# A change to a kernel

A Trainium2 kernel in raw Bass. Each change is traced through the code before it is run; then its result is given, and at the end why.

## The inputs

From the reference program:

~~~python
D_MODEL = 1024
BATCH = 1
SEQ = 1024
DEPTH = 1
DEC_BATCH = 1
DEC_SEQ = 1024
PAST_LEN = 128
GRID_W = 64
D_ATTN = D_MODEL // 2
HEAD_DIM = 64
N_Q_HEADS = D_ATTN // HEAD_DIM
N_KV_HEADS = 2
Q_PER_KV = N_Q_HEADS // N_KV_HEADS
KV_WIDTH = N_KV_HEADS * HEAD_DIM
Q_BLOCK = 128
ROPE_THETA = 10000.0
ROPE_SECTION = HEAD_DIM // 2
QK_EPS = 1e-6
D_LRU = D_MODEL - D_ATTN
N_LRU_HEADS = 8
LRU_HEAD_DIM = D_LRU // N_LRU_HEADS
CONV_WIDTH = 4
CONV_LEFT = CONV_WIDTH // 2
LRU_C = 8.0
D_MIX = D_ATTN + D_LRU
D_IN_PROJ = D_ATTN + 2 * KV_WIDTH + 2 * D_LRU
N_GROUPS = 4
EXPERTS_PER_GROUP = 4
N_EXPERTS = N_GROUPS * EXPERTS_PER_GROUP
TOP_K = 2
D_EXPERT = 256
LN_EPS = 1e-5
DEEPNORM_ALPHA = (2.0 * DEPTH) ** 0.25
DEEPNORM_BETA = (8.0 * DEPTH) ** -0.25
kernel_name = 'hymba_rglru_axial_gqa_hmoe_encoder'
~~~

The reference program's inputs, by name, type and shape:

~~~text
x_prompt: float32 [1, 1024, 1024]
x_sample: float32 [1, 1024, 1024]
ln_in_g: float32 [1024]
ln_in_b: float32 [1024]
w_in: float32 [1, 1024, 1792]
conv_w: float32 [1, 4, 512]
conv_b: float32 [1, 512]
lru_wa: float32 [1, 2, 8, 64, 64]
lru_ba: float32 [1, 2, 8, 64]
lru_wx: float32 [1, 2, 8, 64, 64]
lru_bx: float32 [1, 2, 8, 64]
lru_lambda: float32 [1, 2, 512]
q_norm_g: float32 [1, 64]
k_norm_g: float32 [1, 64]
attn_out_g: float32 [1, 512]
lru_out_g: float32 [1, 512]
w_out: float32 [1, 1024, 1024]
ln1_g: float32 [1, 1024]
ln1_b: float32 [1, 1024]
router_wg: float32 [1, 1024, 4]
router_bg: float32 [1, 4]
router_we: float32 [1, 1024, 4, 4]
router_be: float32 [1, 4, 4]
exp_w1: float32 [1, 16, 1024, 256]
exp_w3: float32 [1, 16, 1024, 256]
exp_w2: float32 [1, 16, 256, 1024]
ln2_g: float32 [1, 1024]
ln2_b: float32 [1, 1024]
~~~

## The kernel

This version passes the check below. Parts that the changes do not touch are left out, as marked.

~~~python
import math
from contextlib import ExitStack, contextmanager
import concourse.bass as bass
from concourse import mybir
F32 = mybir.dt.float32
BF16 = mybir.dt.bfloat16
F32R = mybir.dt.float32r
I32 = mybir.dt.int32
U32 = mybir.dt.uint32
ALU = mybir.AluOpType
ACT = mybir.ActivationFunctionType
AX = mybir.AxisListType.X
P = 128
D = 1024
KD = D // P
SEQS = 2
SEQ = 1024
T = SEQS * SEQ
NT = T // P
TPS = SEQ // P
CH = 256
NC = T // CH
CPS = SEQ // CH
HD = 64
NQ = 8
NKV = 2
NH = NQ + NKV
QW = NQ * HD
KVW = NKV * HD
QKVW = QW + 2 * KVW
QKW = QW + KVW
LW = 512
FT = LW // P
# ... lines 34 to 37 left out
NE = G * E_IN_G
DE = 256
KE = DE // P
RW = G + NE
NQW = QKVW + RW
DW = D + RW
# ... lines 44 to 54 left out
    def __init__(self, eng, sem, done=0):
        self.eng, self.sem, self.done, self.n = eng, sem, done, 0
# ... lines 57 to 81 left out
def build(nc, x, ln_in_g, ln_in_b, w_in, conv_w, conv_b, lru_wa, lru_ba, lru_wx, lru_bx, lru_lambda,
          q_norm_g, k_norm_g, attn_out_g, lru_out_g, w_out, ln1_g, ln1_b, router_wg, router_bg,
          router_we, router_be, exp_w1, exp_w3, exp_w2, ln2_g, ln2_b, rope, out):
    h_dram = nc.dram_tensor("h_dram", (T, DW), F32, kind="Internal").ap()
    ht_hi_dram = nc.dram_tensor("ht_hi_dram", (NT, P, KD * P), F32, kind="Internal").ap()
    ht_lo_dram = nc.dram_tensor("ht_lo_dram", (NT, P, KD * P), F32, kind="Internal").ap()
    q_dram = nc.dram_tensor("q_dram", (NT, P, NQ * P), F32, kind="Internal").ap()
    h1_dram = nc.dram_tensor("h1_dram", (T + P, D + NE), F32, kind="Internal").ap()
    sum_dram = nc.dram_tensor("sum_dram", (T + P, D), F32, kind="Internal").ap()
    xc_dram = nc.dram_tensor("xc_dram", (FT, P, T), F32, kind="Internal").ap()
    y_dram = nc.dram_tensor("y_dram", (FT, P, T), F32, kind="Internal").ap()
    lru_dram = nc.dram_tensor("lru_dram", (FT, P, T), F32, kind="Internal").ap()
    with ExitStack() as whole:
        sb = lambda n, s, d=F32: whole.enter_context(nc.sbuf_tensor(n, s, d))
        ident = sb("ident", [P, P])
        identr = sb("identr", [P, P], F32R)
        logits = sb("logits", [P, NT, RW])
        with ExitStack() as kept:
            sb = lambda n, s, d=F32: kept.enter_context(nc.sbuf_tensor(n, s, d))
            k_hi = sb("k_hi", [P, NKV, T], F32R)
            k_lo = sb("k_lo", [P, NKV, T], F32R)
            v_all = sb("v_all", [P, NT, KVW])
# ... lines 104 to 109 stand in the diff
                with nc.sbuf_tensor("ln_in_g_b", [P, KD * QKVW + D], F32) as hi_room:
                    pass
                wq_hi = sb("wq_hi", [P, KD, NQW], F32R)
                hr = sb("h_router", [P, NT, RW])
                k_st = [sb("k_st0", [P, 2, NKV, 2, HD], F32R)]
                used = KD * NQW + NT * RW + 2 * KVW * 2
                sb("hi_end", [P, KD * QKVW + D - used])
                with nc.sbuf_tensor("wl_raw", [P, KD, 2 * FT * P], F32) as wl_raw:
# ... lines 118 to 123 stand in the diff
                qk_g = sb("qk_g_b", [P, 2, HD])
                qk_small = [sb(n, [P, 2, NH]) for n in ("ss", "ms", "tmp_qk", "rs")]
                used = 2 * FT * CH + FT + KD * NQW + 2 * KVW * 2 + 2 * HD + 4 * 2 * NH
                sb("lo_end", [P, KD * 2 * FT * P + D - used])
                ln_rows = (hi_room[:, KD * QKVW:], lo_room[:, KD * 2 * FT * P:])
                lru_rows = [sb(n, [P, *shape, FT]) for n, shape in
                            (("lam_t", [2]), ("conv_w_t", [TAPS]), ("conv_b_t", []), ("gate_b", [4]))]
                quarter_decay = sb("quarter_decay", [P, 2, FT])
                nhalf_decay = sb("nhalf_decay", [P, 2, FT])
                project_xy(nc, x, ln_in_g, ln_in_b, w_in, ident, identr, xc_dram, y_dram, k_hi, k_lo, v_all, wq_raw, wq_hi, wl_raw, wq_lo,
                           spare, h_dram, ht_hi_dram, ht_lo_dram, (conv_w, conv_b, lru_ba, lru_bx, lru_lambda), lru_rows,
# ... lines 135 to 142 stand in the diff
        tile_expert = sb("tile_expert", [P, MT + 1], I32)
        split_at = sb("split_at", [P, MT], I32)
        pair_live = sb("pair_live", [P, MT // 2], I32)
        last_tile = sb("last_tile", [P, 1], I32)
        tables = (lists, tile_expert, split_at, pair_live, last_tile)
        with ExitStack() as kept:
            sb = lambda n, s, d=F32: kept.enter_context(nc.sbuf_tensor(n, s, d))
            up_w = [sb(n, [P, 2, KD, 2 * DE], d) for n, d in (("up_raw", F32), ("up_hi", F32R), ("up_lo", F32R))]
            down_w = [sb(n, [P, 2, KE, D], d) for n, d in (("down_raw", F32), ("down_hi", F32R), ("down_lo", F32R))]
            route(nc, logits, *tables, h1_dram, exp_w1, exp_w3, exp_w2, up_w, down_w)
            with semaphores(nc, "s_") as sem:
# ... lines 154 to 156 left out
                experts(nc, exp_w1, exp_w3, exp_w2, up_w, down_w, ident, *tables, h1_dram, sum_dram,
# ... lines 158 to 160 left out
def semaphores(nc, prefix):
    held = []
    def sem(name):
        held.append(nc.alloc_semaphore(prefix + name))
        return held[-1]
    yield sem
    nc.clear_and_free_semaphores(held)
    nc.all_engine_barrier()
def row(ap, n):
    return ap.rearrange("(o n) -> o n", o=1).broadcast_to([P, n])
def project_xy(nc, x, ln_g, ln_b, w_in, ident, identr, xc_dram, y_dram, k_hi, k_lo, v_all, wq_raw, wq_hi, raw, wq_lo,
               spare, h_dram, ht_hi_dram, ht_lo_dram, lru_vectors, lru_rows, quarter_decay, nhalf_decay,
               router, r_w, w_r, ln_rows):
    with ExitStack() as ctx:
        sb = lambda n, s, d=F32: ctx.enter_context(nc.sbuf_tensor(n, s, d))
        ps = lambda n, s, d=F32: ctx.enter_context(nc.psum_tensor(n, s, d))
        sem = ctx.enter_context(semaphores(nc, "a_"))
# ... lines 178 to 245 left out
        def _(sp):
# ... lines 247 to 251 left out
            for b in range(NB):
                if b == 0:
                    sp.dma_start(g_b[:], row(ln_g, D)).then_inc(ln_sem, 16)
                    sp.dma_start(b_b[:], row(ln_b, D)).then_inc(ln_sem, 16)
# ... lines 256 to 273 left out
        def _(pool):
            pool.memset(ident[:], 0.0).then_inc(id_sem, 1)
# ... lines 276 to 317 left out
        def _(act):
            def split(b):
                cols = slice(b * BW, (b + 1) * BW)
                act.wait_ge(w_in_sem[b], 16)
                act.activation(w_hi[:, :, cols], raw[:, :, cols], ACT.Copy).then_inc(hi_made, 1)
# ... lines 323 to 327 left out
            def turn(c):
                u = c % 2
                for j in range(2):
# ... lines 331 to 335 left out
                    act.activation(t_hi[u][:, j], tps[j][:], ACT.Copy).then_inc(hi_done, 1)
                    act.wait_ge(h_done, t + 1)
                    act.dma_start(h_dram[t * P:(t + 1) * P, 0:D], ht[j]).then_inc(h_stored[j], 16)
            def store_turned(c):
# ... lines 340 to 343 left out
                act.dma_start(tiles(ht_hi_dram), halves(k_hi)).then_inc(t_stored[u], 16)
                act.wait_ge(lo_done, 2 * c + 2)
                act.dma_start(tiles(ht_lo_dram), halves(k_lo)).then_inc(t_stored[u], 16)
            def evict(c, f):
                n = NF * c + f
                if f < FT:
# ... lines 350 to 352 left out
                    act.activation(xw[:, f, HALO:HALO + CH], acc[f % ACCS][:, 0:CH], ACT.Copy).then_inc(acc_free, 1)
# ... lines 354 to 375 left out
            def store_conv(c):
                a, b = span(c)
                first = c * CH - 1
# ... lines 379 to 389 left out
            for c in range(NC):
                for f in range(NF):
# ... lines 392 to 406 left out
                    if c == NC - 1 and f < FT:
                        for k in (2 * f, 2 * f + 1):
# ... lines 409 to 412 left out
                            act.activation(wq_hi[:, k, 0:QKVW], wq_raw[:, k, 0:QKVW], ACT.Copy).then_inc(wq_made, 1)
                        if f == FT - 1:
                            act.wait_ge(router_made, 2)
                            act.activation(wq_hi[:, :, QKVW:], r_w[:, :, 0, :], ACT.Copy).then_inc(wq_made, 1)
                if c == 3:
                    act.wait_ge(mag_done, 1)
                    act.activation(e[:], mag[:], ACT.Exp, scale=-1.0).then_inc(e_done, 1)
# ... lines 420 to 426 left out
        def _(dve):
            link = Chain(dve, dve_link)
            dve.wait_ge(id_sem, 2)
            dve.tensor_copy(identr[:], ident[:]).then_inc(id_sem, 1)
# ... lines 431 to 550 left out
def load_router(nc, sp, router_wg, router_we, ln1_g, ln1_b, r_w, ln1_cols, loaded):
    with nc.allow_non_contiguous_dma("router columns and small per-feature vectors"):
        sp.dma_start(r_w[:, :, 0, 0:G], router_wg[0].rearrange("(k p) g -> p k g", p=P)).then_inc(loaded, 16)
        sp.dma_start(r_w[:, :, 0, G:RW], router_we[0].rearrange("(k p) g e -> p k (g e)", p=P)).then_inc(loaded, 16)
        for n, src in enumerate((ln1_g, ln1_b)):
            sp.dma_start(ln1_cols[:, n, :], src[0].rearrange("(k p) -> p k", p=P)).then_inc(loaded, 16)
def load_lru_rows(nc, sp, lru_ba, lru_bx, lru_lambda, lam, gb, loaded):
    with nc.allow_non_contiguous_dma("small per-feature vectors"):
        sp.dma_start(lam[:], lru_lambda[0].rearrange("d (f p) -> p d f", p=P)).then_inc(loaded, 16)
        for n, src in enumerate((lru_ba, lru_bx)):
            for d in range(2):
                sp.dma_start(gb[:, 2 * d + n], src[0, d].rearrange("h i -> (h i)").rearrange("(f p) -> p f", p=P))\
# ... lines 563 to 569 stand in the diff
        sem = ctx.enter_context(semaphores(nc, "b_"))
        SUMS = 800
        UNITS = [(s, f) for s in range(SEQS) for f in range(FT)]
        NU = len(UNITS)
        TILES = [NT - 1, NT - 2] + list(range(NT - 2))
        turned_last = lambda t: [v[:, 1, :].rearrange("p (j k n) -> p j k n", j=2, k=KD)[:, t % 2] for v in (k_hi, k_lo)]
        GROUPS = [[0]] + [[2 * g - 1, 2 * g] for g in range(1, NU)] + [[NT - 1]]
        NG = 4
        GH = 2 * NG
        hr, k_st, g_b, (ss, ms, tmp, rs), wo_late = small_rooms
        gtab = sb("rope_gain", [P, 2, TPS, 2, HD])
        with nc.sbuf_tensor("w_out_rows", [P, 4 * D], F32) as c_room:
# ... lines 582 to 596 left out
        q_t = room(NQ * P).bitcast(F32R).rearrange("p (h t) -> p h t", h=NQ)
# ... lines 598 to 601 left out
        warm = sb("tanh_warm", [P, 1])
# ... lines 603 to 637 left out
        q_stored = sem("q_stored")
# ... lines 639 to 649 left out
        scans_done = sem("scans_done")
# ... lines 651 to 653 left out
        ones_made = sem("ones_made_b")
# ... lines 655 to 666 left out
        def _(sp):
            def load_c(t):
# ... lines 669 to 671 left out
                for dst, src in ((c_hi, ht_hi_dram), (c_lo, ht_lo_dram)):
                    sp.dma_start(dst[u][:].rearrange("p k t -> p (k t)").bitcast(F32), src[TILES[t]]).then_inc(c_in[u], 16)
# ... lines 674 to 686 left out
            def store(n):
                sp.wait_ge(out_done, n + 1)
                sp.dma_start(unit(lru_dram, n), ys[:]).then_inc(lru_stored, 16)
            load_x(0)
            sp.dma_start(g_b[:, 0, :], row(q_g[0], HD)).then_inc(rows_in, 16)
            sp.dma_start(g_b[:, 1, :], row(k_g[0], HD)).then_inc(rows_in, 16)
# ... lines 693 to 703 left out
            for g in range(1, len(GROUPS)):
# ... lines 705 to 711 left out
                if g == NU - 1:
                    for n, (a, b) in enumerate(WO_LOADS):
# ... lines 714 to 716 left out
                        elif b <= 4:
                            sp.wait_ge(gates_done, GH * NU)
# ... lines 719 to 722 left out
                    store(NU - 2)
# ... lines 724 to 728 left out
                    load_y(NU - 1)
                    continue
                if g == NU:
# ... lines 732 to 737 stand in the diff
            sp.wait_ge(lru_stored, 16 * NU)
            sp.wait_ge(hr_stored, 16)
        @block.tensor
        def _(pe):
            def sums(n, out, first=SUMS):
                pe.wait_ge(ones_made, 1)
                pe.wait_ge(squared, n + 1)
                for c in range(TPS):
                    last = pe.matmul(out[:, first + c:first + c + 1], r[n % 2][:, 1, c * P:(c + 1) * P], ones[:, 0:1],
                                     start=True, stop=True)
                return last
            def front(t, unit=None):
                u = t % 2
                c = (c_hi[u], c_lo[u]) if t >= 2 else turned_last(TILES[t])
# ... lines 752 to 761 left out
            def turn_w(n):
# ... lines 763 to 766 left out
                if n < 2:
                    pe.wait_ge(sig_done, GH * NU)
# ... lines 769 to 829 left out
            for n in range(UNITS_W):
# ... lines 831 to 837 left out
                if n == 5:
                    pe.wait_ge(v_done, NT)
                    sums(NU - 2, pj[1]).then_inc(last_sums, 1)
                if n == 9:
                    turn_r(0)
                if n == 14:
                    sums(NU - 1, pj[1], SUMS + TPS).then_inc(last_sums, 1)
            turn_r(1)
        @block.scalar
        def _(act):
# ... lines 848 to 852 left out
            def square(t, unit=None):
# ... lines 854 to 861 left out
                act.activation(xr[u], pj[u][:, 0:QKW], ACT.Copy).then_inc(copied, 1)
                if unit is not None:
                    keep_sums(unit, u)
                act.activation(hr[:, TILES[t], :], pj[u][:, QKVW:NQW], ACT.Copy).then_inc(hr_done, 1)
                act.activation(v_all[:, TILES[t], :], pj[u][:, QKW:QKVW], ACT.Copy).then_inc(v_done, 1)
# ... lines 867 to 875 left out
            def evict_q(t):
                if 0 < t < NT - 1:
                    act.wait_ge(q_stored, 16 * t)
                for part in range(2):
                    use = 3 * t + part
                    act.wait_ge(tr_done, use + 1)
                    act.activation(q_rows(t)[:, 4 * part:4 * part + 4], tr[use % 2][:].bitcast(F32), ACT.Copy).then_inc(tr_free, 1)
            def evict_k(t):
                act.wait_ge(tr_free, 3 * t + 2)
                act.dma_start(q_dram[TILES[t]], q_rows(t).rearrange("p h t -> p (h t)").bitcast(F32)).then_inc(q_stored, 16)
# ... lines 886 to 891 left out
            def read_w(n):
# ... lines 893 to 895 left out
                act.activation(wo_t[n % 2][:, 0:512], gp[n % 2][:], ACT.Copy).then_inc(wo_read, 1)
            def read_r(half):
                act.wait_ge(wo_times, UNITS_W // 2 * (half + 1))
                if half == 0:
                    act.wait_ge(product_done, NU)
                act.activation(th[0:RW, half, 0:512], pj[0][0:RW, half * 512:(half + 1) * 512], ACT.Copy).then_inc(wr_read, 1)
            def tanh_table():
                act.wait_ge(ones_made, 1)
                act.activation(warm[:], ones[:, 0:1], ACT.Tanh)
            def gate_tanhs(n, pair):
# ... lines 906 to 908 left out
                if of_input and n:
                    act.wait_ge(scans_done, n)
# ... lines 911 to 916 left out
            def decays(n):
# ... lines 918 to 926 left out
                for d in range(2):
                    nhalf = nhalf_decay[:, d, f:f + 1]
                    act.activation(a[:, d], a[:, d], ACT.Exp, bias=nhalf, scale=nhalf).then_inc(da_done, 1)
# ... lines 930 to 986 left out
            act.wait_ge(q_stored, 16 * NT)
        @block.vector
        def _(dve):
# ... lines 990 to 1002 left out
            def scans(n):
# ... lines 1004 to 1006 left out
                dve.tensor_tensor_scan(a[:, 1, ::-1], a[:, 1, ::-1], i[:, 1, ::-1], 0.0, ALU.mult, ALU.add)\
                   .then_inc(scans_done, 1)
            def output(n):
                h = r[n % 2]
                dve.wait_ge(scans_done, n + 1)
# ... lines 1012 to 1025 left out
            def normed(t):
                u = t % 2
                dve.wait_ge(copied, t + 1)
                dve.tensor_tensor(by_head(xr[u]), by_head(xr[u]),
                                  rs[:, u].unsqueeze(2).broadcast_to([P, NH, HD]), ALU.mult).then_inc(xr_done, 1)
# ... lines 1031 to 1044 left out
            dve.memset(ones[:], 1.0).then_inc(ones_made, 1)
# ... lines 1046 to 1065 left out
        def _(pool):
# ... lines 1067 to 1081 left out
            def swap(t):
# ... lines 1083 to 1087 left out
                for kind, a, b in KINDS:
# ... lines 1089 to 1091 left out
                    for f in range(2):
                        last = pool.tensor_tensor(b5[:, :, :, f, :], x5[:, :, :, 1 - f, :],
                                                  s5[:, :, :, f, :].broadcast_to([P, b - a, 2, HD // 4]), ALU.mult)
                last.then_inc(b_done, 1)
            def split(t):
# ... lines 1097 to 1099 left out
                pool.tensor_tensor(q_st[u][:, :, 1, :], rows[:, 0:NQ, :], q_st[u][:, :, 0, :].bitcast(F32), ALU.subtract)
                pool.tensor_tensor(k_st[u][:, 1], rows[:, NQ:NH, :].unsqueeze(2).broadcast_to([P, NKV, 2, HD]),
                                   k_st[u][:, 0].bitcast(F32), ALU.subtract).then_inc(lo_done, 1)
            for g, group in enumerate(GROUPS):
                for t in GROUPS[g - 1] if g else []:
                    split(t)
                for t in group:
                    swap(t)
            split(NT - 1)
# ... lines 1109 to 1115 stand in the diff
        ps = lambda n, s, d=F32: ctx.enter_context(nc.psum_tensor("d_" + n, s, d))
        sem = ctx.enter_context(semaphores(nc, "d_"))
        GQ = NQ // NKV
# ... lines 1119 to 1124 stand in the diff
        out_g = sb("out_g", [P, KD])
        g_b = sb("ln1_g_b", [P, D])
        b_b = sb("ln1_b_b", [P, D])
        rb_b = sb("router_b", [P, RW])
# ... lines 1129 to 1153 stand in the diff
        hb = sb("h_tile", [P, DW])
        s_t = [sb(f"s_tile{u}", [P, DW]) for u in range(2)]
        h1 = sb("h1_tile", [P, D])
        stats = sb("stats1", [P, 12])
# ... lines 1158 to 1160 left out
        s_ps = [ps(f"s_ps{j}", [P, SEQ]) for j in range(2)]
# ... lines 1162 to 1168 left out
        raw_in = [sem(f"wo_raw_loaded{j}") for j in range(2)]
        ones_made = sem("ones_made")
        vh_made = sem("v_hi_made")
        vl_made = sem("v_lo_made")
# ... lines 1173 to 1179 stand in the diff
        tr_done = [sem(f"probs_transposed{c}") for c in range(2)]
        pth_done = [sem(f"probs_t_hi_done{c}") for c in range(2)]
        ptl_done = [sem(f"probs_t_lo_done{c}") for c in range(2)]
# ... lines 1183 to 1215 left out
        def run_heads(eng, first, head, aux):
            def tile(t, u, s, post=True, late=True, is_last=False):
                for h in range(NQ):
                    nxt = [(t, u, i) if i < NQ else None if is_last else (t + 1, 1 - u, i - NQ) for i in (h + 1, h + 2)]
                    head(t, u, s, h, nxt, post, lambda: aux(t, u, h, post, late))
            first()
            tile(0, 0, 0, post=False, late=False)
            tile(1, 1, 0, late=False)
            for s in range(SEQS):
                with eng.Fori(max(1, s * TPS // 2), min((s + 1) * TPS // 2, NT // 2 - 1)) as n:
                    tile(2 * n, 0, s)
                    tile(2 * n + 1, 1, s)
            tile(NT - 2, 0, SEQS - 1)
            tile(NT - 1, 1, SEQS - 1, is_last=True)
        @block.sync
        def _(sp):
            def load_q(t, u):
                sp.dma_start(q_t[u][:].rearrange("p h t -> p (h t)").bitcast(F32),
                             q_dram[bass.ds(t, 1)].rearrange("o p n -> (o p) n")).then_inc(q_in[u], 16)
            def load_h(t):
                sp.dma_start(hb[:], h_dram[bass.ds(t * P, P), :]).then_inc(h_in, 16)
            def load_y(t):
                sp.dma_start(yt[:], lru_dram[:, :, bass.ds(t * P, P)].rearrange("f p t -> p f t")).then_inc(y_in, 16)
            def store_h1(t):
                sp.wait_ge(h1_done, 2 * t + 2)
# ... lines 1241 to 1248 stand in the diff
                for k in range(2):
                    sp.dma_start(raw[k], w_out[0, k * P:(k + 1) * P, :]).then_inc(raw_in[k], 16)
                load_y(0)
            sp.dma_start(rb_b[:, 0:G], row(router_bg[0], G)).then_inc(rows_in, 16)
            sp.dma_start(rb_b[:, G:RW], row(router_be[0].rearrange("g e -> (g e)"), NE)).then_inc(rows_in, 16)
            sp.dma_start(g_b[:], row(ln_g[0], D)).then_inc(rows_in, 16)
            sp.dma_start(b_b[:], row(ln_b[0], D)).then_inc(rows_in, 16)
            load_h(0)
            for k in range(2, KD):
                sp.wait_ge(lo_made, k - 1)
                sp.dma_start(raw[k % 2], w_out[0, k * P:(k + 1) * P, :]).then_inc(raw_in[k % 2], 16)
            sp.wait_ge(yl_done, 1)
            load_y(1)
            def during(t, u, late=True, is_last=False):
                if not is_last:
                    sp.wait_ge(s_done, NQ * t)
# ... lines 1265 to 1267 left out
                sp.wait_ge(m_free, NQ * t + 5)
# ... lines 1269 to 1279 left out
            for dst in (h1_dram, sum_dram):
                sp.dma_start(dst[T:T + P, 0:D], h1[:]).then_inc(h1_stored, 16)
            sp.wait_ge(last_h1, 2)
            for dst in (h1_dram, sum_dram):
                sp.dma_start(dst[T - P:T, 0:D], s_t[1][:, 0:D]).then_inc(h1_stored, 16)
# ... lines 1285 to 1291 stand in the diff
                for c in range(2):
                    out = s_ps[h % 2][:, c * 512:(c + 1) * 512]
                    keys = bass.ds((t // TPS) * SEQ + c * 512, 512)
                    pe.matmul(out, q_t[u][:, h, :], k_hi[:, h // GQ, keys], start=True, stop=False)
                    last = pe.matmul(out, q_t[u][:, h, :], k_lo[:, h // GQ, keys], start=False, stop=True)
                last.then_inc(s_done, 1)
            def head(t, u, s, h, nxt, post, beside):
                n = NQ * t + h
                pe.wait_ge(p_done, n + 1)
                for c in range(2):
                    need(pe, ptl_done[c], n)
                    for j in range(HALF):
                        k = c * HALF + j
                        last = pe.transpose(pt_ps[c][:, j, :], pr[h % 2][:, k * P:(k + 1) * P], ident[:])
# ... lines 1306 to 1321 left out
            def turn_back(t, i):
                pe.wait_ge(ots_done, PAIRS * t + i + 1)
                need(pe, back_free, PAIRS * t + i)
                for e in range(2):
                    last = pe.transpose(ot_ps[:, BACK + e * P:BACK + (e + 1) * P], ot[:, e * P:(e + 1) * P], ident[:])
                last.then_inc(back_done, 1)
            def project_to(out, first_k, cut):
                lo, hi = CUTS[cut]
                for k in range(FT):
                    kk = first_k + k
                    last = three_pass(pe, out[:, 0:hi - lo], (m_hi[:, kk, :], m_lo[:, kk, :]),
                                      (w_hi[:, kk, lo:hi], w_lo[:, kk, lo:hi]), k == 0, k == FT - 1)
                return last
            def project(first_k, cut):
                project_to(m_ps[:], first_k, cut).then_inc(m_done, 1)
            def turn_o():
                for k in range(FT):
# ... lines 1339 to 1344 stand in the diff
                last.then_inc(rows_done, 1)
            def aux(t, u, h, post, late):
                if h == 0 and post:
                    turn_back(t - 1, PAIRS - 1)
# ... lines 1349 to 1352 left out
                need(pe, m_free, NQ * t + h)
# ... lines 1354 to 1364 left out
                if h == 1:
                    pe.wait_ge(on_act, (PAIRS - 1) * t)
# ... lines 1367 to 1370 left out
                if h in (3, 5, 6):
                    project(0, (3, 5, 6).index(h))
            run_heads(pe, lambda: (scores(0, 0, 0), scores(0, 0, 1)), head, aux)
            pe.wait_ge(m_free, NQ * NT)
            pe.wait_ge(yl_done, NT)
            project_to(last_out[0], FT, 0).then_inc(lru_proj, 1)
            turn_back(NT - 1, PAIRS - 1)
            project_to(last_out[1], FT, 1).then_inc(lru_proj, 1)
            pe.wait_ge(on_act, (PAIRS - 1) * NT)
            pe.wait_ge(on_dve, NT)
            turn_o()
            project_to(last_out[2], FT, 2).then_inc(lru_proj, 1)
            pe.wait_ge(m_free, NQ * NT + 1)
            for cut in range(3):
                project_to(last_out[3 + cut], 0, cut).then_inc(attn_proj, 1)
# ... lines 1386 to 1392 stand in the diff
                need(act, tr_done[1], n - 1)
                act.activation(pr[h % 2][:], s_ps[h % 2][:], ACT.Exp, bias=nm[:, u, h:h + 1],
                               accum_out=rsum[:, u, h:h + 1]).then_inc(p_done, 1)
            def read_o(t, i):
                act.wait_ge(ot_done, PAIRS * t + i + 1)
                need(act, back_done, PAIRS * t + i)
                act.activation(ot[:], ot_ps[:, 0:2 * P], ACT.Copy).then_inc(ots_done, 1)
            def head(t, u, s, h, nxt, post, beside):
                n = NQ * t + h
                if h % 2 == 0 and h:
                    read_o(t, h // 2 - 1)
                if h == 0 and post:
                    read_o(t - 1, PAIRS - 1)
                need(act, ot_done, PAIRS * t + h // 2)
                for c in range(2):
                    act.wait_ge(tr_done[c], n + 1)
                    act.activation(pt_hi[:, c * HALF:(c + 1) * HALF, h % 2], pt_ps[c][:], ACT.Copy).then_inc(pth_done[c], 1)
                if nxt[0]:
                    exp(*nxt[0])
                if not post:
                    act.wait_ge(raw_in[h % 2], 16 * (h // 2 + 1))
                    act.wait_ge(out_g_in, 32)
                    act.activation(w_hi[:, h, 0:D], raw[h % 2], ACT.Copy, scale=out_g[:, h:h + 1]).then_inc(hi_made, 1)
                    if h == 1:
                        act.wait_ge(wg_made, 1)
                        act.activation(w_hi[:, :, D:], w_rg[:], ACT.Copy).then_inc(rh_made, 1)
                beside()
            def norm_pair(t, i):
                act.wait_ge(rinv_done, PAIRS * t + i + 1)
                act.wait_ge(back_free, PAIRS * t + i + 1)
                if i == 0:
                    need(act, m_done, NQ * t + 2)
                for e in range(2):
                    head = 2 * i + e
                    last = act.activation(o_n[:, head * HD:(head + 1) * HD], o_sum[:, i, e], ACT.Copy, scale=rinv[:, head:head + 1])
                last.then_inc(on_act, 1)
            def aux(t, u, h, post, late):
                if h % 2 and h > 1:
                    norm_pair(t, h // 2 - 1)
                if h == 1 and post:
                    act.wait_ge(m_done, NQ * t + 2)
                    act.activation(m_hi[:, 0:FT], m_ps[:].rearrange("p (k t) -> p k t", k=FT), ACT.Copy)\
                       .then_inc(mh_done, 1)
                    act.activation(junk[:], o_n[:], ACT.Square, accum_out=ssa[:]).then_inc(ssa_done, 1)
                if h == 4 and late:
                    act.wait_ge(ln_done, t - 1)
                    act.activation(s_t[u][:, 0:D], s_t[u][:, 0:D], ACT.Identity, bias=shift1[:], scale=rr[:, 1:2]).then_inc(xn_done, 1)
                if h == 7:
# ... lines 1441 to 1447 stand in the diff
            act.activation(junk[:], o_n[:], ACT.Square, accum_out=ssa[:]).then_inc(ssa_done, 1)
            act.wait_ge(ln_done, NT - 1)
            act.activation(s_t[0][:, 0:D], s_t[0][:, 0:D], ACT.Identity, bias=shift1[:], scale=rr[:, 1:2]).then_inc(xn_done, 1)
        @block.vector
        def _(dve):
            dve.memset(ones[:], 1.0).then_inc(ones_made, 1)
            dve.memset(var[:], 1.0).then_inc(ones_made, 1)
            dve.wait_ge(ones_made, 2)
# ... lines 1456 to 1460 left out
            def neg_max(t, u, h):
                n = NQ * t + h
                dve.wait_ge(s_done, n + 1)
                dve.tensor_reduce(nm[:, u, h:h + 1], s_ps[h % 2][:], AX, ALU.max, negate=True).then_inc(nm_done, 1)
            def lru_norms():
                link = Chain(dve, dve_link)
                link(dve.tensor_reduce(lru_tmp[:].rearrange("p (s c) -> p s c", s=SEQS),
                                       lru_sums[:].rearrange("p (s f) c -> p s c f", s=SEQS), AX, ALU.add))
# ... lines 1469 to 1477 stand in the diff
                dve.tensor_tensor(vs[:, :, :, 1], v_all[:].rearrange("p t (g d) -> p t g d", g=NKV),
                                  vs[:, :, :, 0].bitcast(F32), ALU.subtract).then_inc(vl_made, 1)
            def head(t, u, s, h, nxt, post, beside):
                n = NQ * t + h
                for c in range(2):
                    part = slice(c * HALF, (c + 1) * HALF)
                    dve.wait_ge(pth_done[c], n + 1)
                    dve.tensor_tensor(pt_lo[:, part, h % 2], pt_ps[c][:], pt_hi[:, part, h % 2].bitcast(F32), ALU.subtract)\
# ... lines 1486 to 1501 left out
            def add_parts(t, u, i):
                pair = slice(2 * i, 2 * i + 2)
                dve.wait_ge(back_done, PAIRS * t + i + 1)
# ... lines 1505 to 1510 left out
            def norm_last_pair(t):
                i = PAIRS - 1
                dve.wait_ge(rinv_done, PAIRS * t + i + 1)
                dve.wait_ge(back_free, PAIRS * t + i + 1)
# ... lines 1515 to 1519 left out
                dve.tensor_tensor(o_n[:, 2 * i * HD:2 * (i + 1) * HD].rearrange("p (e d) -> p e d", e=2), o_sum[:, i],
                                  rinv[:, 2 * i:2 * i + 2].unsqueeze(2).broadcast_to([P, 2, HD]), ALU.mult).then_inc(on_dve, 1)
# ... lines 1522 to 1561 left out
            def aux(t, u, h, post, late):
# ... lines 1563 to 1571 left out
                if h == 1:
                    if post:
                        dve.wait_ge(mh_done, t)
                        dve.tensor_tensor(m_lo[:, 0:FT], m_ps[:].rearrange("p (k t) -> p k t", k=FT),
                                          m_hi[:, 0:FT].bitcast(F32), ALU.subtract).then_inc(m_free, 1)
# ... lines 1577 to 1593 left out
                if h == 7:
                    dve.wait_ge(yh_done, t + 1)
                    dve.tensor_tensor(m_lo[:, FT:KD], yt[:], m_hi[:, FT:KD].bitcast(F32), ALU.subtract).then_inc(yl_done, 1)
# ... lines 1597 to 1605 left out
            dve.tensor_tensor(m_lo[:, 0:FT], m_ps[:].rearrange("p (k t) -> p k t", k=FT),
                              m_hi[:, 0:FT].bitcast(F32), ALU.subtract).then_inc(m_free, 1)
# ... lines 1608 to 1658 left out
def route(nc, logits, lists, tile_expert, split_at, pair_live, last_tile, h1_dram,
          exp_w1, exp_w3, exp_w2, up_w, down_w):
    with ExitStack() as ctx:
        sb = lambda n, s, d=F32: ctx.enter_context(nc.sbuf_tensor("r_" + n, s, d))
        sem = ctx.enter_context(semaphores(nc, "r_"))
# ... lines 1664 to 1711 left out
        spare = sb("spare", [P, 1])
# ... lines 1713 to 1717 left out
        PAIRS = 2 * NT
# ... lines 1719 to 1754 left out
        def _(pool):
# ... lines 1756 to 1769 left out
            pool.tensor_copy(spare[:], spare_i[:]).then_inc(made, 1)
# ... lines 1771 to 1786 left out
        def _(act):
            act.wait_ge(gd_done, 1)
            act.activation(ge[:], gd[:], ACT.Exp).then_inc(ge_done, 1)
            act.wait_ge(made, G + 7)
            act.activation(lanes[:], lane_f[:].unsqueeze(2).broadcast_to([P, P, PAIRS]), ACT.Copy).then_inc(spread, 1)
            act.wait_ge(gap_done, 1)
            act.activation(x2[:], gap[:], ACT.Exp).then_inc(x2_done, 1)
            act.activation(tiles[:], tile_f[:].unsqueeze(2).broadcast_to([P, MT, PAIRS]), ACT.Copy).then_inc(spread, 1)
            act.wait_ge(gates_done, 1)
            with nc.allow_non_contiguous_dma("the gates' columns of h1's rows"):
                act.dma_start(h1_dram.rearrange("(t p) n -> p t n", p=P)[:, :, D:], gate[0][:]).then_inc(gates_stored, 16)
            act.wait_ge(w_in[0], 48)
            for w in (up_w, down_w):
                act.activation(w[1][:, 0], w[0][:, 0], ACT.Copy).then_inc(hi_made, 1)
# ... lines 1801 to 1899 left out
        def _(pe):
# ... lines 1901 to 1908 left out
            for n in range(PAIRS):
                pe.wait_ge(pairs_hot, (n * PARTS // PAIRS + 1) * (1 + VALS))
                last = pe.matmul(list_ps[:], hot_lane[:, :, n], val_tile[:, :, :, n], start=n == 0, stop=n == PAIRS - 1)
            last.then_inc(listed, 1)
def experts(nc, exp_w1, exp_w3, exp_w2, up_w, down_w, ident, lists, tile_expert, split_at, pair_live, last_tile,
            h1_dram, sum_dram, first_rows, rows_in):
    with ExitStack() as ctx:
        sb = lambda n, s, d=F32: ctx.enter_context(nc.sbuf_tensor("e_" + n, s, d))
        ps = lambda n, s, d=F32: ctx.enter_context(nc.psum_tensor("e_" + n, s, d))
        sem = ctx.enter_context(semaphores(nc, "e_"))
# ... lines 1919 to 1936 left out
        yt = [sb(f"yt{u}", [P, D]) for u in range(2)]
# ... lines 1938 to 1990 left out
        def run_tiles(eng, begin, ahead, split_first, up, turn, down, turn_hid, split_rest, last_down=None):
# ... lines 1992 to 2027 left out
        def _(sp):
# ... lines 2029 to 2044 left out
            for t in range(EARLY):
                sp.dma_start(first_rows[t], sum_dram[t * P:(t + 1) * P, :]).then_inc(rows_in[t], 16)
        @block.gpsimd
        def _(pool):
            def ahead(j, u):
                pool.wait_ge(ix_done, j + 1)
                pool.nop(nofuse=True)
                pool.indirect_dma_start(xg[u][:], None, h1_dram, bass.IndirectOffsetOnAxis(ix[u][:, 0:1], 0))\
                    .then_inc(x_in[u], 16)
# ... lines 2054 to 2118 left out
        def _(act):
# ... lines 2120 to 2124 left out
            def split_up(e, parts):
                for i in parts:
                    rows = slice(i * (KD // UP_PARTS), (i + 1) * (KD // UP_PARTS))
                    act.wait_ge(go, 1)
                    act.activation(buffer(up_hi, e, rows), buffer(up_raw, e, rows), ACT.Copy).then_inc(up_hi_made, 1)
# ... lines 2130 to 2144 left out
            def turn(j, u):
                for c in range(2):
                    act.wait_ge(t_done[c], j + 1)
                    act.activation(xt_hi[u][:, c * HALF:(c + 1) * HALF], t_ps[c][:], ACT.Copy).then_inc(xh_done[c], 1)
# ... lines 2149 to 2154 left out
            def turn_hid(j, u):
                act.wait_ge(h_done, j + 1)
                act.activation(ht_hi[:], h_ps[:], ACT.Copy).then_inc(hh_done, 1)
            run_tiles(act, begin, skip, split_first, up, turn, down, turn_hid, split_rest)
        @block.vector
        def _(dve):
# ... lines 2161 to 2165 left out
            def index(j, u):
                dve.nop(nofuse=True)
                dve.tensor_copy(ix[u][:], lists[:, bass.ds(j, 1)]).then_inc(ix_done, 1)
            def ahead(j, u):
                dve.wait_ge(t_done[1], j - 1)
                dve.wait_ge(own_done, j - 1)
                index(j, u)
# ... lines 2173 to 2206 left out
def combine(nc, ln_g, ln_b, sum_dram, out, first_rows, x_in):
    with ExitStack() as ctx:
        sb = lambda n, s, d=F32: ctx.enter_context(nc.sbuf_tensor("c_" + n, s, d))
        sem = ctx.enter_context(semaphores(nc, "c_"))
# ... lines 2211 to 2223 left out
        warm = sb("warm", [P, 1])
# ... lines 2225 to 2238 left out
        junk = sb("junk", [P, D])
# ... lines 2240 to 2260 left out
        def _(sp):
            for t in range(EARLY, NT):
                sp.dma_start(x[t], sum_dram[t * P:(t + 1) * P, :]).then_inc(x_in[t], 16)
            for t in STORES:
                if t in DVE_ALL:
                    sp.wait_ge(own_done, DVE_ALL.index(t) + 1)
                else:
                    sp.wait_ge(o_done, ON_ACT.index(t) + 1)
# ... lines 2269 to 2279 left out
        def _(dve):
# ... lines 2281 to 2314 left out
            def gain(g):
                for t in range(FIRSTS[g], FIRSTS[g] + SIZES[g]):
                    if t in SHARED:
                        dve.wait_ge(spread, 2)
                        dve.wait_ge(xn_done, ON_ACT.index(t) + 1)
# ... lines 2320 to 2345 left out
        def _(act):
            act.dma_start(rows[0][:], ln_g.rearrange("(o n) -> o n", o=1)).then_inc(rows_in, 16)
# ... lines 2348 to 2446 left out
~~~

## The check

Each version is built for the chip and then run in the instruction-level simulator with its race detector on. The run must end, and the outputs must be finite and agree with the reference within bounds. A version can fail by a data race, a semaphore race, a deadlock, NaN or inf, wrong values, a read of memory that it has not written, or a refusal by the build. The simulator fills memory that was never written with NaN and refuses most reads of bytes that still belong to an earlier tile.

## Change 1, to the kernel above

~~~diff
--- before.py
+++ after.py
@@ -104,6 +104,8 @@
             w_r = sb("w_out_router", [P, KD, RW])
             r_w = logits[:].rearrange("p (k c) r -> p k c r", c=2)
             lru_sums = sb("lru_sums", [P, SEQS * FT, TPS])
+            ahead = kept.enter_context(semaphores(nc, "q_"))
+            q_in = [ahead(f"q_loaded{u}") for u in range(2)]
             with ExitStack() as front:
                 sb = lambda n, s, d=F32: front.enter_context(nc.sbuf_tensor(n, s, d))
                 wq_raw = sb("wq_raw", [P, KD, QKVW])
@@ -118,6 +120,8 @@
                     pass
                 with nc.sbuf_tensor("ln_in_b_b", [P, KD * 2 * FT * P + D], F32) as lo_room:
                     pass
+                with ExitStack() as places:
+                    q_t = [places.enter_context(nc.sbuf_tensor(f"q_tile{u}", [P, NQ, P], F32R)) for u in range(2)]
                 spare = sb("spare", [P, 2 * FT * CH + FT])
                 wq_lo = sb("wq_lo", [P, KD, NQW], F32R)
                 k_st.append(sb("k_st1", [P, 2, NKV, 2, HD], F32R))
@@ -135,8 +139,8 @@
                            quarter_decay, nhalf_decay, (router_wg, router_we, ln1_g, ln1_b), r_w, w_r, ln_rows)
                 qkv_lru(nc, wq_raw, wq_hi, wq_lo, spare, q_norm_g, k_norm_g, rope, ident, identr, ht_hi_dram, ht_lo_dram, k_hi, k_lo,
                         v_all, q_dram, lru_wa, lru_wx, xc_dram, y_dram, lru_dram, lru_rows[3], quarter_decay, nhalf_decay, lru_sums,
-                        w_out, r_w, w_r, h_dram, (hr, k_st, qk_g, qk_small, hi_room))
-            attend(nc, w_out, attn_out_g, lru_out_g, ln1_g, ln1_b, router_bg, router_be, r_w, w_r, ident, k_hi, k_lo, v_all, lru_dram, lru_sums, h_dram, q_dram, h1_dram, sum_dram,
+                        w_out, r_w, w_r, h_dram, (hr, k_st, qk_g, qk_small, hi_room), q_t, q_in)
+            attend(nc, q_t, q_in, w_out, attn_out_g, lru_out_g, ln1_g, ln1_b, router_bg, router_be, r_w, w_r, ident, k_hi, k_lo, v_all, lru_dram, lru_sums, h_dram, q_dram, h1_dram, sum_dram,
                    logits)
         sb = lambda n, s, d=F32: whole.enter_context(nc.sbuf_tensor(n, s, d))
         lists = sb("lists", [P, MT + 3], U32)
@@ -563,7 +567,7 @@
                   .then_inc(loaded, 16)
 def qkv_lru(nc, raw, w_hi, w_lo, spare, q_g, k_g, rope, ident, identr, ht_hi_dram, ht_lo_dram, k_hi, k_lo, v_all, q_dram,
             lru_wa, lru_wx, xc_dram, y_dram, lru_dram, gb, quarter_decay, nhalf_decay, lru_sums, w_out, r_w, w_r, h_dram,
-            small_rooms):
+            small_rooms, q_ahead, q_in):
     with ExitStack() as ctx:
         sb = lambda n, s, d=F32: ctx.enter_context(nc.sbuf_tensor(n, s, d))
         ps = lambda n, s, d=F32: ctx.enter_context(nc.psum_tensor(n, s, d))
@@ -732,6 +736,11 @@
                     sp.wait_ge(hr_done, NT)
                     with nc.allow_non_contiguous_dma("the router's columns of h's rows"):
                         sp.dma_start(h_dram.rearrange("(t p) n -> p t n", p=P)[:, :, D:], hr[:]).then_inc(hr_stored, 16)
+                if g == NU:
+                    sp.wait_ge(scans_done, NU)
+                    sp.wait_ge(q_stored, 16 * (TILES.index(1) + 1))
+                    for u in range(2):
+                        sp.dma_start(q_ahead[u][:].rearrange("p h t -> p (h t)").bitcast(F32), q_dram[u]).then_inc(q_in[u], 16)
                 store(g - 1)
                 if g < NU:
                     load_y(g)
@@ -1109,7 +1118,7 @@
 def need(eng, sem, value):
     if not (isinstance(value, int) and value < 1):
         eng.wait_ge(sem, value)
-def attend(nc, w_out, attn_g, lru_g, ln_g, ln_b, router_bg, router_be, r_w, w_r, ident,
+def attend(nc, q_t, q_in, w_out, attn_g, lru_g, ln_g, ln_b, router_bg, router_be, r_w, w_r, ident,
            k_hi, k_lo, v_all, lru_dram, lru_sums, h_dram, q_dram, h1_dram, sum_dram, logits):
     with ExitStack() as ctx:
         sb = lambda n, s, d=F32: ctx.enter_context(nc.sbuf_tensor("d_" + n, s, d))
@@ -1119,6 +1128,16 @@
         HALF = TPS // 2
         PAIRS = NQ // 2
         BACK = 2 * P
+        vs = sb("v_split", [P, NT, NKV, 2, HD], F32R)
+        pr = [sb(f"probs{j}", [P, SEQ]) for j in range(2)]
+        pt_hi = sb("probs_t_hi", [P, TPS, 2, P], F32R)
+        pt_lo = sb("probs_t_lo", [P, TPS, 2, P], F32R)
+        o_sum = sb("o_sum", [P, PAIRS, 2, HD])
+        o_n = sb("o_n", [P, QW])
+        junk = sb("junk", [P, QW])
+        yt = sb("lru_tile", [P, FT, P])
+        m_hi = sb("m_hi", [P, KD, P], F32R)
+        sb("place_of_q_tiles", [P, 2 * NQ * P])
         w_hi = sb("wo_hi", [P, KD, DW], F32R)
         w_lo = sb("wo_lo", [P, KD, DW], F32R)
         w_rg = sb("w_out_router_gain", [P, KD, RW])
@@ -1129,25 +1148,16 @@
         r_rows = sb("router_rows", [P, 2, RW])
         r_off = sb("router_offset", [P, RW])
         ones = sb("ones", [P, P])
-        vs = sb("v_split", [P, NT, NKV, 2, HD], F32R)
-        q_t = [sb(f"q_tile{u}", [P, NQ, P], F32R) for u in range(2)]
-        pr = [sb(f"probs{j}", [P, SEQ]) for j in range(2)]
-        pt_hi = sb("probs_t_hi", [P, TPS, 2, P], F32R)
-        pt_lo = sb("probs_t_lo", [P, TPS, 2, P], F32R)
         ot = sb("o_t", [P, 2 * P])
         nm = sb("neg_max", [P, 2, NQ])
         rsum = sb("rsum", [P, 2, NQ])
         rinv = sb("rinv", [P, NQ])
-        o_sum = sb("o_sum", [P, PAIRS, 2, HD])
-        o_n = sb("o_n", [P, QW])
-        junk = sb("junk", [P, QW])
-        yt = sb("lru_tile", [P, FT, P])
         lru_var = sb("lru_var", [P, NT])
         lru_tmp = sb("lru_tmp", [P, NT])
         rl = sb("lru_rstd", [P, NT])
-        m_hi = sb("m_hi", [P, KD, P], F32R)
         m_lo = sb("m_lo", [P, KD, P], F32R)
         ssa = sb("ssa", [P, 1])
+        warm = sb("exp_warm", [P, 1])
         var = sb("vars", [P, 2])
         rr = sb("rstds", [P, 2])
         tmp = sb("tmp_a", [P, 2])
@@ -1173,7 +1183,6 @@
         dve_link = sem("dve_link_d")
         hi_made = sem("wo_hi_made")
         lo_made = sem("wo_lo_made")
-        q_in = [sem(f"q_loaded{u}") for u in range(2)]
         s_done = sem("scores_done")
         nm_done = sem("neg_max_done")
         p_done = sem("probs_done")
@@ -1241,8 +1250,6 @@
                 for dst in (h1_dram, sum_dram):
                     sp.dma_start(dst[bass.ds(t * P, P), 0:D], h1[:]).then_inc(h1_stored, 16)
             sp.sem_inc(h1_stored, 32)
-            load_q(0, 0)
-            load_q(1, 1)
             with nc.allow_non_contiguous_dma("small per-feature vectors and router columns"):
                 sp.dma_start(out_g[:, 0:FT], attn_g[0].rearrange("(f p) -> p f", p=P)).then_inc(out_g_in, 16)
                 sp.dma_start(out_g[:, FT:KD], lru_g[0].rearrange("(f p) -> p f", p=P)).then_inc(out_g_in, 16)
@@ -1285,7 +1292,6 @@
             sp.wait_ge(h1_stored, 32 * NT + 64)
         @block.tensor
         def _(pe):
-            pe.wait_ge(ones_made, 2)
             def scores(t, u, h):
                 if h == 0:
                     pe.wait_ge(q_in[u], 8 * (t - u) + 16)
@@ -1339,6 +1345,7 @@
                     last = pe.transpose(m_ps[:, k * P:(k + 1) * P], o_n[:, k * P:(k + 1) * P], ident[:])
                 last.then_inc(m_done, 1)
             def sum_router():
+                pe.wait_ge(ones_made, 2)
                 for k in range(KD):
                     last = pe.matmul(m_ps[:, 0:2 * RW], ones[:], r_w[:, k].rearrange("p c r -> p (c r)"),
                                      start=k == 0, stop=k == KD - 1)
@@ -1386,7 +1393,7 @@
         @block.scalar
         def _(act):
             act.sem_inc(xn_done, 1)
-            act.activation(vs[:, :, :, 0], v_all[:].rearrange("p t (g d) -> p t g d", g=NKV), ACT.Copy).then_inc(vh_made, 1)
+            act.activation(warm[:], ident[:, 0:1], ACT.Exp)
             def exp(t, u, h):
                 n = NQ * t + h
                 act.wait_ge(nm_done, n + 1)
@@ -1441,7 +1448,10 @@
                     act.wait_ge(y_in, 16 * t + 16)
                     act.wait_ge(m_done, NQ * t + 5)
                     act.activation(m_hi[:, FT:KD], yt[:], ACT.Copy).then_inc(yh_done, 1)
-            run_heads(act, lambda: exp(0, 0, 0), head, aux)
+            def first():
+                exp(0, 0, 0)
+                act.activation(vs[:, :, :, 0], v_all[:].rearrange("p t (g d) -> p t g d", g=NKV), ACT.Copy).then_inc(vh_made, 1)
+            run_heads(act, first, head, aux)
             read_o(NT - 1, PAIRS - 1)
             act.wait_ge(m_done, NQ * NT + 1)
             act.activation(m_hi[:, 0:FT], m_ps[:].rearrange("p (k t) -> p k t", k=FT), ACT.Copy).then_inc(mh_done, 1)
@@ -1469,9 +1479,9 @@
                 link(dve.tensor_scalar(lru_var[:], lru_tmp[:], ALPHA ** 2 / LW, LN_EPS * ALPHA ** 2, ALU.mult, ALU.add))
                 rsqrt(dve, link, lru_var[:], rl[:], lru_tmp[:], wide=True)
             def first():
-                lru_norms()
                 neg_max(0, 0, 0)
                 neg_max(0, 0, 1)
+                lru_norms()
                 dve.wait_ge(vh_made, 1)
                 dve.wait_ge(out_g_in, 32)
                 dve.tensor_tensor(w_rg[:], w_r[:], out_g[:].unsqueeze(2).broadcast_to([P, KD, RW]), ALU.mult).then_inc(wg_made, 1)
~~~

### Trace

1. The hunks, in order.
- `build`: `q_in[0..1]` become semaphores of a new group `"q_"`, held by `kept`.
- `build`: `q_tile0/1` ([P, 8, 128] F32R) are allocated and released at once, just before `spare`.
- Calls and signatures pass `q_t`, `q_in` to `qkv_lru` and `attend`.
- `qkv_lru`, SP, `g == NU`: waits on `scans_done` and `q_stored`, then two DMAs `q_dram[u]` into `q_ahead[u]`, each +16 on `q_in[u]`.
- `attend`: allocations reordered, `place_of_q_tiles` added, local `q_t` and `q_in` removed, `warm` added.
- SP: `load_q(0, 0)` and `load_q(1, 1)` removed.
- PE: the `ones_made` wait moves into `sum_router`.
- ACT: a warm-up Exp; the `vs` copy moves behind `exp(0, 0, 0)`.
- DVE: `lru_norms()` moves behind two `neg_max`.

2. Place of `q_t` in `front`, in 4-byte elements from the start of `front`. QKVW = 512 + 256 = 768, and `r_w` gives RW = G + 16 with G = 4, so RW = 20 and NQW = 788. The arithmetic of `hi_end` and `lo_end` shows that a released tensor's bytes go to the next allocation. `wq_raw` is [P, 8, 768] = 6144. `hi_room` is 6144 + 1024 = 7168, filled exactly by `wq_hi`, `hr`, `k_st0` and `hi_end`. `lo_room` therefore starts at 13312. `q_t` takes 2 × 1024 elements, [13312, 15360). `spare` is 2·4·256 + 4 = 2052 elements, [13312, 15364). Both q tiles lie inside `spare`, and `wq_lo` begins beyond them.

3. Place of the hole in `attend`. `q_` adds no SBUF, so `attend` starts where `front` started. The sum before the hole: `vs` 16·2·2·64 = 4096, `pr` 2048, `pt_hi` 2048, `pt_lo` 2048, `o_sum` 512, `o_n` 512, `junk` 512, `yt` 512, `m_hi` 1024. Running totals: 4096, 6144, 8192, 10240, 10752, 11264, 11776, 12288, 13312. `place_of_q_tiles` covers [13312, 15360), the same range as in step 2. All sizes are multiples of 512 elements, so padding shifts nothing. No other tensor of `attend` overlaps `q_t`. The growth of `attend` is `warm` alone.

4. Do the early loads overwrite `spare` while `qkv_lru` still uses it? UNITS has 2·4 entries, so NU = 8, and GROUPS has 1 + 7 + 1 = 9 entries; `g` runs 1..8 and `g == NU` is the last trip. The lines that carve `spare` are left out. The printed scan is `tensor_tensor_scan(a[:, 1, ::-1], a[:, 1, ::-1], i[:, 1, ::-1], ...).then_inc(scans_done, 1)`. It reads `i` and writes `a`. `i` is [2, SEQ] in shape by its indexing, 2048 elements, and `gate_tanhs` rewrites the input gate after `act.wait_ge(scans_done, n)`, so `scans_done` is the existing release of that buffer. `sp.wait_ge(scans_done, NU)` is the final count, 8, which only the last scan reaches. `output(n)` runs later on `h = r[n % 2]` and the scan results; its body is left out. On the printed lines, every read of `i` ends before the DMAs issue.

5. Is `q_dram[0]` and `q_dram[1]` written first? TILES = [15, 14, 0, 1, 2, ...], so `TILES.index(1)` = 3 and the wait is `q_stored >= 64`. `evict_k(t)` stores `q_dram[TILES[t]]`, so stores t = 2 and t = 3 fill tiles 0 and 1.

6. Can 64 be met by mixed increments? The Trainium skill, DMA: Bandwidth & Descriptors, warns that two DMAs in flight on one semaphore can fill a count early. `evict_q(t)` holds `if 0 < t < NT - 1: act.wait_ge(q_stored, 16 * t)` on ACT, the engine that issues the stores.
- t = 1: waits for 16, store 0 complete, then store 1.
- t = 3: waits for 48, then store 3 brings 64.
- t = 4: waits for 64 before store 4 can issue, since `evict_k(4)` needs `tr_free >= 14`, raised by `evict_q(4)`.
- t = 15: no wait, so stores 14 and 15 may overlap, at counts 224 to 256.
The value 64 is thus reached only by stores 0 to 3 in full; the overlap at the tail lies far above it. ACT waits on this same value, and SP's wait adds a second reader only.

7. Deadlock on SP? The new waits sit before `store(7)`. Scan 7 needs its gates and loads, issued in trips up to `g == NU - 1`. `store(n)` waits for `out_done >= n + 1`, which follows `scans_done >= n + 1`, so `store(7)` already implied `scans_done >= 8`. The `hr_done >= NT` wait just above implies tile 15 was projected, long after store 3 was due. Neither wait needs anything SP issues later.

8. Counts on `q_in`. `scores` waits `8 * (t - u) + 16`: t = 0 and t = 1 give 16, t = 2 and t = 3 give 32, t = 15 gives 8·14 + 16 = 128, eight loads. The early DMAs supply the first 16 on each semaphore, one DMA per semaphore, as the removed `load_q` lines did. `qkv_lru` clears only the `"b_"` group, so these counts survive its barrier. The removed lines carried no waits.

9. DMAs in flight over the barrier. SP does not wait for `q_in` in `qkv_lru`. The first reader of `q_t[u]` is the PE matmul behind `pe.wait_ge(q_in[u], 16)`. The next writer is the later `load_q`, behind `sp.wait_ge(s_done, NQ * t)`, which follows those matmuls. The bytes are written and read under the same handle, `q_tile{u}`; `place_of_q_tiles` is never accessed. The source `q_dram[0..1]` is not rewritten. The DMA view is `.bitcast(F32)` on both sides, so SP issues no cast.

10. Clearing `"q_"`. It runs when `kept` closes, after `attend`'s own `all_engine_barrier`. Each increment was waited for by PE, up to 128, before that barrier.

11. PE without the opening wait. `scores` reads `q_t`, `k_hi`, `k_lo`; `head` reads `pr` and `ident`. The printed PE reader of `ones` is `sum_router`, now behind `pe.wait_ge(ones_made, 2)`. Parts of `head` and `aux` are left out.

12. ACT. `warm` is written from `ident[:, 0:1]`, set in `project_xy` before two barriers; it is SBUF to SBUF and never read. Its neighbour `exp(0, 0, 0)` writes `pr[0]` and `rsum`, and the `vs` copy reads `v_all`: disjoint bytes.

13. The new start order. PE scores (0,0,0) raises `s_done` to 1; DVE `neg_max` raises `nm_done`; ACT `exp` runs, then `vh_made` = 1; DVE's `wait_ge(vh_made, 1)` comes after both `neg_max` calls, so no cycle forms. ACT reads `s_ps[0]` after `nm_done >= 1` while DVE reads `s_ps[1]`, different banks. `lru_norms` touches `lru_sums`, `lru_tmp`, `lru_var`, `rl` only, chained by `link`. `vs[..., 1]` still follows `vh_made`.

14. Weighing. The addresses agree at 13312, the semaphore counts are unchanged, and no cycle appears. The riskiest new access is the early DMA over `spare`, closed by `sp.wait_ge(scans_done, NU)` for the scan's input; the carving of `spare` is unprinted, which leaves a race there as the main residual risk. The forecast is a pass.

Verdict before the run: it passes the check (chance of passing: 77 in 100).

### Result

The version passed the check. It also gave the right result on a Trainium2 chip.

## Why change 1 passed

A near version read memory that it had not written, or went out of bounds:

~~~text
RuntimeError: Attempt to read data for sbuf tensor d_q_tile0 (id: 69) accessed memory that's potentially conflicting with
  - spare (line 110, 
~~~

From that version to this one (the hunks that bear on the fault; 3 others are left out):

~~~diff
--- before.py
+++ after.py
@@ -121,4 +121,6 @@
                 with nc.sbuf_tensor("ln_in_b_b", [P, KD * 2 * FT * P + D], F32) as lo_room:
                     pass
+                with ExitStack() as places:
+                    q_t = [places.enter_context(nc.sbuf_tensor(f"q_tile{u}", [P, NQ, P], F32R)) for u in range(2)]
                 spare = sb("spare", [P, 2 * FT * CH + FT])
                 wq_lo = sb("wq_lo", [P, KD, NQW], F32R)
@@ -739,5 +741,5 @@
                     sp.wait_ge(q_stored, 16 * (TILES.index(1) + 1))
                     for u in range(2):
-                        sp.dma_start(spare[:, u * NQ * P:(u + 1) * NQ * P], q_dram[u]).then_inc(q_in[u], 16)
+                        sp.dma_start(q_ahead[u][:].rearrange("p h t -> p (h t)").bitcast(F32), q_dram[u]).then_inc(q_in[u], 16)
                 store(g - 1)
                 if g < NU:
@@ -1136,5 +1138,5 @@
         yt = sb("lru_tile", [P, FT, P])
         m_hi = sb("m_hi", [P, KD, P], F32R)
-        q_t = [sb(f"q_tile{u}", [P, NQ, P], F32R) for u in range(2)]
+        sb("place_of_q_tiles", [P, 2 * NQ * P])
         w_hi = sb("wo_hi", [P, KD, DW], F32R)
         w_lo = sb("wo_lo", [P, KD, DW], F32R)
~~~

The weak point is the handover of the first two q tiles from `qkv_lru` to `attend` across the barrier. Address and ownership both have to agree.

Address: `q_tile0/1` start at 6144 + 7168 = 13312 elements from the start of `front`. In `attend` the ten tensors (`pr` is two) before `sb("place_of_q_tiles", [P, 2 * NQ * P])` sum to 13312, so the unused tensor keeps that range free.

Ownership decides the case. The rule comes from the check and the message, not from a skill page: the simulator refuses most reads while the bytes belong to another tensor. The near version loaded with `sp.dma_start(spare[:, u * NQ * P:(u + 1) * NQ * P], q_dram[u])` and allocated `q_t` afresh in `attend`. The first read of `d_q_tile0`, likely the matmul in `scores(0, 0, 0)`, met bytes written under `spare`, the pair the message names. Here the DMA writes `q_ahead[u]`, and `attend` reads the same handle `q_t[u]` behind `pe.wait_ge(q_in[u], 8 * (t - u) + 16)`.

Both versions move the same bytes, so the near refusal is likely the checker's alone (near version on a chip: not run). The waits on `scans_done` and on `q_stored >= 64` order the early loads.

The trace in hindsight. Step 9 decided it: write and read under one handle, `q_tile{u}`. Steps 2 and 3 gave 13312 on both sides, which recounts correctly.

Step 2: "`r_w` gives RW = G + 16 with G = 4" names `r_w` as the source, though `RW = G + NE` defines it; 4 + 16 = 20 stands.

Step 9: "`.bitcast(F32)` on both sides" is false, since only the destination is bitcast. The source `q_dram[u]` is declared F32, so the dtypes still agree and no cast arises.

Step 4 rested on left-out lines: that `spare` holds `i`, and its 2048 elements, were guessed. Steps 7, 9, 11 and 13 leaned partly on unprinted bodies (gate loads, the later `load_q` call, `head`, `aux`, `rsqrt`).

The pass with the race detector on settles the doubt of step 14: no unordered access to `spare` was found.

To carry over. When a load is moved into an earlier phase and its target aliases another tensor, check that the DMA writes under the same tensor handle that the later phase reads, and add up the allocations in both phases to confirm the reserved range matches.
